# A change to a kernel

A Trainium2 kernel in raw Bass. Each change is traced through the code before it is run; then its result is given, and at the end why.

## The inputs

From the reference program:

~~~python
D_MODEL = 1024
BATCH = 1
SEQ = 128
DEPTH = 2
DEC_BATCH = 1
DEC_SEQ = 512
PAST_LEN = 128
GRID_W = 64
N_EVEN = (DEPTH + 1) // 2
N_ODD = DEPTH // 2
N_MOD = 6
RMS_EPS = 1e-6
ROPE_THETA = 10000.0
NEG_INF = -1e30
Q_BLOCK = 128
CONV_DIM = 512
CONV_W = 3
HEAD_DIM_B = 64
N_HEADS_B = 8
N_KV_B = 2
WINDOW = 128
BAND_BLOCK = 128
EVEN_IN = 3 * CONV_DIM + (N_HEADS_B + 2 * N_KV_B) * HEAD_DIM_B
EVEN_OUT = CONV_DIM + N_HEADS_B * HEAD_DIM_B
N_HEADS_C = 8
Q_LORA = 384
KV_LORA = 256
NOPE_C = 64
ROPE_C = 32
V_DIM_C = 64
MLA_SCALE = (NOPE_C + ROPE_C) ** -0.5
CHUNK = 128
N_GROUPS_D = 4
GROUP_DIM_D = 128
D_D = N_GROUPS_D * GROUP_DIM_D
ODD_IN = Q_LORA + KV_LORA + ROPE_C + 2 * D_D
ODD_OUT = N_HEADS_C * V_DIM_C + D_D
PEER_HEADS = 8
PEER_DK = 256
N_KEYS = 128
N_EXPERTS = N_KEYS * N_KEYS
PEER_TOPK = 16
PEER_BLOCK = 128
kernel_name = "hybrid_diffusion_prefix_step"
~~~

The reference program's inputs, by name, type and shape:

~~~text
x_prompt: float32 [1, 128, 1024]
x_sample: float32 [1, 512, 1024]
cache_attn_k: float32 [1, 1, 128, 2, 64]
cache_attn_v: float32 [1, 1, 128, 2, 64]
cache_mla_ckv: float32 [1, 1, 128, 256]
cache_mla_krope: float32 [1, 1, 128, 32]
c: float32 [1, 1024]
c_ctx: float32 [1024]
w_mod: float32 [2, 1024, 6144]
b_mod: float32 [2, 6144]
g_norm1: float32 [2, 1024]
g_norm2: float32 [2, 1024]
ev_w_in: float32 [1, 1024, 2304]
ev_conv_w: float32 [1, 3, 512]
ev_sink: float32 [1, 8]
ev_w_out: float32 [1, 1024, 1024]
od_w_in: float32 [1, 1024, 1696]
od_g_qnorm: float32 [1, 384]
od_w_uq: float32 [1, 384, 768]
od_g_kvnorm: float32 [1, 256]
od_w_ukv: float32 [1, 256, 1024]
od_g_sgu: float32 [1, 512]
od_w_spatial: float32 [1, 4, 128, 128]
od_b_spatial: float32 [1, 4, 128]
od_w_out: float32 [1, 1024, 1024]
peer_wq: float32 [2, 1024, 2048]
peer_subkeys: float32 [2, 8, 2, 128, 128]
peer_u: float32 [2, 16384, 1024]
peer_v: float32 [2, 16384, 1024]
g_final: float32 [1024]
~~~

## The kernel

This version passes the check below. Parts that the changes do not touch are left out, as marked.

~~~python
import concourse.bass as bass
from concourse import mybir
from contextlib import ExitStack
P = 128
D, KD = 1024, 8
NP_TOK, NL_TOK = 128, 512
T, NT = 640, 5
HALF = 320
NKEY, PICKS = 128, 128
NH = 8
EPS = 1e-6
SCALE_B, SCALE_C = 64.0 ** -0.5, 96.0 ** -0.5
SPLIT, FOUND = 8, 8
# ... lines 14 to 17 left out
    def add(layer, kind, n, made=1, size=1024, together=False):
# ... lines 19 to 41 left out
    slot, before, loads, had = [], [], [], {}
# ... lines 43 to 56 left out
def build(nc, a):
    F, R, U32, BF = mybir.dt.float32, mybir.dt.float32r, mybir.dt.uint32, mybir.dt.bfloat16
    ALU, ACT, AX = mybir.AluOpType, mybir.ActivationFunctionType, mybir.AxisListType
    ctx = ExitStack()
    with ctx:
# ... lines 62 to 65 left out
        def at(name, shape, off, dt=F):
            return nc.alloc_sbuf_tensor_at(name, shape, dt, offset=off)
# ... lines 68 to 116 left out
        work = end[0]
# ... lines 118 to 127 left out
        vv = at("vv", [P, NT, 512], work + 20480)
        vt1 = at("vt1", [P, 6, 512], work + 20480)
        cq = at("cq", [P, 3, T], work + 32768)
        ckv = at("ckv", [P, 2, T], work + 40448)
        ckv_old = at("ckv_old", [P, 2, P], work + 45568)
        kr = at("kr", [32, T], work + 46592)
        kr_rope = at("kr_rope", [32, 2, NL_TOK], work + 49152)
        p_sb = at("p_sb", [P, 2, T], work + 46592)
        pt1 = at("pt1", [P, T], work + 51712)
        ws_t = at("ws_t", [P, 4, P], work)
        b_s = at("b_s", [1, 4, P], work + 2048)
        g_sgu = at("g_sgu", [P, 512], work + 4096)
        cq_hi = at("cq_hi", [P, 3, T], act_at, R)
        cq_lo = at("cq_lo", [P, 3, T], act_at + 7680, R)
        ckv_hi = at("ckv_hi", [P, 2, 768], act_at + 15360, R)
        ckv_lo = at("ckv_lo", [P, 2, 768], act_at + 21504, R)
        k_head = at("k_head", [96, 2, 768], act_at + 27648)
        q_head = at("q_head", [96, 2, T], act_at + 33792)
        c_all = at("c_all", [P, 2, D], work + 54272)
        w_mod = at("w_mod", [P, BY_DVE, D], act_at)
        w_mod0 = at("w_mod0", [P, FIRST_MOD - BY_DVE, D], work)
        w_mod_b = at("w_mod_b", [P, 2, D], work + 36416)
        w_mod_d = [at(f"w_mod_d{i}", [P, D], (work + 49152, tmp_at)[i]) for i in range(2)]
        w_mod_c = at("w_mod_c", [P, 3, D], work + 20480)
        w_mod_v = [at(f"w_mod_v{i}", [P, D], act_at + 32768 + 4096 * i) for i in range(2)]
        w_mod_u = at("w_mod_u", [P, 4, D], work + 16384)
        unread_u = at("unread_u", [P, 2, D], work + 32768)
        unread = at("unread", [P, D], a_out_at)
        scores = at("scores", [P, NT, 16, NKEY], work)
        subk = at("subk", [P, 16, NKEY], work + 40960)
        cand = at("cand", [P, NH, 16, 16], work + 40960)
        top_v = at("top_v", [P, 16, 16], work + 49152)
        top_i = at("top_i", [P, 16, 16], work + 50176, U32)
        top_f = at("top_f", [P, 16, 16], work + 51200)
        best = at("best", [P, NH, 16], work + 52224)
        place = at("place", [P, NH, 16], work + 52736, U32)
        part_i = at("part_i", [P, NH, 16], work + 53248, U32)
        part_f = at("part_f", [P, NH, 16], work + 53760)
        gate_v = at("gate_v", [P, NT - 1, PICKS], work + 8192)
        spot_i = at("spot_i", [P, NT - 1, PICKS], work + 10240, U32)
        spot, repeated = at("spot", [P, PICKS], work + 49152), at("repeated", [P, PICKS], work + 49664)
        aside, some = at("aside", [P, PICKS], work + 50176), at("some", [P, PICKS], work + 50688)
        same, same_g = at("same", [P, 16 * 112], work + 40960), at("same_g", [P, 16 * 112], work + 16384)
        zeros = [at(f"zeros{l}", [P, NL_TOK], work + (34368, 54272)[l]) for l in range(2)]
        ag = at("ag", [P, 4, 2, NL_TOK], work)
        p_his = at("p_his", [P, SPLIT, NL_TOK], act_at, R)
        p_los = at("p_los", [P, SPLIT, NL_TOK], act_at + 16384, R)
        found = at("found", [P, FOUND, D], work + 16384)
        total = at("total", [P, D], a_out_at)
        unread_v = at("unread_v", [P, D], tmp_at)
        where = at("where", [P, 2, PICKS], work + 45056)
        where_i = at("where_i", [P, 2, PICKS], rope_at, U32)
        pick_act = at("pick_act", [P, PICKS], rope_at + 1024)
        part_now = at("part_now", [P, 8], rope_at + 1536)
        p_out = [at("p_out0", [P, 512], mask_at), at("p_out1", [P, 512], rope_at + 2048)]
        l_out = [at(f"l_out{i}", [P, NL_TOK], a_out_at + 2048 * i) for i in range(2)]
        gate_d = [nc.dram_tensor(f"gate_d{l}", (SPOTS + NL_TOK * PICKS, 1), F, kind="Internal").ap() for l in range(2)]
        gate_rows = [t[0:SPOTS].rearrange("(c p t) o -> c p (t o)", c=NKEY, p=P) for t in gate_d]
        act_p = [nc.dram_tensor(f"act_p{l}", (NKEY * P * NP_TOK, 1), F, kind="Internal").ap() for l in range(2)]
        act_p_rows = [t.rearrange("(t e) o -> t (e o)", t=NP_TOK) for t in act_p]
        acc = [ctx.enter_context(nc.psum_tensor(f"acc{i}", [P, 2, 512], F)) for i in range(2)]
        aux = [ctx.enter_context(nc.psum_tensor(f"aux{i}", [P, 2, 512], F)) for i in range(2)]
        const_in = sem("const_in")
        const1_in, cache_in, cache1_in = sem("const1_in"), sem("cache_in"), sem("cache1_in")
        raw_in = [sem(f"raw_in{i}") for i in range(SPLIT)]
        hi_done, lo_done, slot_ready = sem("hi_done"), sem("lo_done"), sem("slot_ready")
        made = sem("made")
        taken = [sem(f"taken{i}") for i in range(2)]
        mod_in = [sem(f"mod_in{i}") for i in range(FIRST_MOD)]
        mod_b_in = [sem(f"mod_b_in{i}") for i in range(2)]
        mod_d_in = [sem(f"mod_d_in{i}") for i in range(2)]
        mod_c_in = [sem(f"mod_c_in{i}") for i in range(3)]
        x_in, ones_in, c_cols_in, c_ready = sem("x_in"), sem("ones_in"), sem("c_cols_in"), sem("c_ready")
        mod_pe_used = sem("mod_pe_used")
        mod_used, silu_ready = sem("mod_used"), sem("silu_ready")
        mod_v_in = [sem(f"mod_v_in{i}") for i in range(2)]
        mod_u_in, mod_u_used = [sem(f"mod_u_in{i}") for i in range(4)], sem("mod_u_used")
        mod_v_used, mod_v_sum, c_in = sem("mod_v_used"), sem("mod_v_sum"), sem("c_in")
        dve_step, modulated = sem("dve_step"), sem("modulated")
        sq_ready, sq_used = sem("sq_ready"), sem("sq_used")
        var_ready, rstd_ready = sem("var_ready"), sem("rstd_ready")
        h_ready, hi_ready, lo_ready = sem("h_ready"), sem("hi_ready"), sem("lo_ready")
        rope_done, rope_applied = sem("rope_done"), sem("rope_applied")
        s_done, s_read = sem("s_done"), sem("s_read")
        neg_ready, e_ready, p_ready = sem("neg_ready"), sem("e_ready"), sem("p_ready")
        pt_done, pt_ready, pv_done, pv_read = sem("pt_done"), sem("pt_ready"), sem("pv_done"), sem("pv_read")
        state_out = sem("state_out")
        mix_done, mix_read, vv_ready = sem("mix_done"), sem("mix_read"), sem("vv_ready")
        conv_ready, ss_ready, ss_inv, ss_root = sem("conv_ready"), sem("ss_ready"), sem("ss_inv"), sem("ss_root")
        lat_norm, lat_hi, lat_lo, kr_ready = sem("lat_norm"), sem("lat_hi"), sem("lat_lo"), sem("kr_ready")
        sc_done, sc_read = sem("sc_done"), sem("sc_read")
        subk_in = sem("subk_in")
        shifted, exp_done, picks_ready = sem("shifted"), sem("exp_done"), sem("picks_ready")
        zero_ready, zero_out = sem("zero_ready"), [sem(f"zero_out{l}") for l in range(2)]
        spots_ready, spots_out = sem("spots_ready"), [sem(f"spots_out{t}") for t in range(NT - 1)]
        a_st = [sem(f"a_stored{i}") for i in range(2)]
        ag_in = [sem(f"ag_in{i}") for i in range(4)]
        p_made, p_hi, p_lo = sem("p_made"), sem("p_hi"), sem("p_lo")
        v_done, v_taken, v_sum = sem("v_done"), sem("v_taken"), sem("v_sum")
        hi_v, lo_v, where_ready = sem("hi_v"), sem("lo_v"), sem("where_ready")
        found_in = [sem(f"found_in{i}") for i in range(FOUND)]
        act_in = [sem(f"act_in{i}") for i in range(2)]
        made_p, taken_p = sem("made_p"), sem("taken_p")
        p_st = [sem(f"p_stored{i}") for i in range(2)]
        part_ready, added, total_turned = sem("part_ready"), sem("added"), sem("total_turned")
        y_ready, y_out = sem("y_ready"), sem("y_out")
        block = ctx.enter_context(nc.Block())
        N_CONST, N_CONST1 = 10, 5
        MODS_U = 16
        MODS_AT = 14 * SPLIT
        MODS_LATE = 8
        MODS_B, MODS_D, MODS_C = range(16, 26), range(26, 32), range(32, 40)
# ... lines 240 to 249 stand in the diff
        UM = {l: product_at(l, "u") for l in range(2)}
        IN = {l: product_at(l, "in") for l in range(2)}
        DZV = product_at(1, "dzv")
        UKV, HEAD = product_at(1, "ukv_v"), product_at(1, "head")
        UC = {l: chunk_at(l, "u") for l in range(2)}
        VC = {l: chunk_at(l, "v") for l in range(2)}
        A_ALL = (NKEY // 2, NKEY // 2)
        BODIES = NKEY // SPLIT
        NUNIT = NT * NH
        OCTETS = PICKS // 8
        FOURS = NKEY // GROUP
        V_BANKS = [(b, h) for b in ("aux1", "aux0", "acc0", "acc1") for h in range(2)]
        ADDS = [("latent", k) for k in range(4)] + [("prompt", k) for k in range(4)] + \
               [(side, k) for k in range(4, KD) for side in ("latent", "prompt")]
        SQ = [0, 8, 16, 24, 27, 29, 37]
        CONV_FIRST, CONV_EVERY = 2, 3
        MIXED_AT = [34, 35, 36, 37, 38, 39, 40]
        UNITS0 = [(j, s, b) for j in range(4) for s in range(2) for b in range(NT)]
        def local(b):
            lo, hi = max(1, b - 1), min(4, b + 1)
            return lo + 1, hi - lo + 1
        def key_tiles(b):
            return [1] if b == 0 else [0] + [local(b)[0] + c for c in range(local(b)[1])]
        def s_bank(u):
            return aux[0][:, u % 2, :]
        def conv_done(v):
            c = CONV_FIRST + v // CONV_EVERY
            return c if v >= 0 and v % CONV_EVERY == CONV_EVERY - 1 and c < 12 else None
        def keys_of(b):
            return P if b == 0 else P + local(b)[1] * P
        def halves(t):
            return t.rearrange("p (h t) -> p h t", h=2)
        def wait(eng, s, value):
            if not isinstance(value, int) or value > 0:
                eng.wait_ge(s, value)
        def has_taken(eng, m):
            eng.wait_ge(taken[m % 2], m // 2 + 1)
        def split_by_pool(n):
            return n + 1 - SPLIT_BOTH * CHUNKS[n][0]
        def input_by_both(l, c):
            return SPLIT_BOTH * l + c - LATE + 1
        def value_by_both(l, c):
            return SPLIT_BOTH * l + NKEY - LATE + c + 1
# ... lines 293 to 320 left out
        def _(sp):
            def load_chunk(n):
                if BEFORE[n] is not None:
# ... lines 324 to 333 left out
            for l in range(2):
# ... lines 335 to 373 left out
                with sp.Fori(1, MODS_AT // SPLIT if l == 0 else BODIES) as i:
# ... lines 375 to 413 left out
                with sp.Fori(1, BODIES) as i:
# ... lines 415 to 428 left out
        def _(pool):
# ... lines 430 to 438 left out
            def split_loop(l):
                first = UC[l]
                with pool.Fori(0, LATE // SPLIT) as i:
# ... lines 442 to 495 left out
        def _(pe):
# ... lines 497 to 537 left out
            def by_token(m, tiles, width, kt=KD, hi=a_hi, lo=a_lo, weights=None, ready=None):
# ... lines 539 to 542 left out
                if ready is not None:
                    order.sort(key=lambda jk: jk[1])
                for j, k in order:
                    if ready is not None and j == 0:
# ... lines 547 to 673 left out
            def experts(l):
                def latent_steps(m0, w, taken_value, split, split_value):
                    pe.wait_ge(split, split_value)
                    pe.wait_ge(taken[m0 % 2], taken_value)
                    for k in range(KD):
                        mm = linear_step(acc[0][:, m0 % 2, :], w, P, k, KD, a_hi, a_lo, slice(P, T))
                        if k == KD - 1:
                            mm.then_inc(made, 1)
                        yield
                def prompt_steps(g, first_slot, bank):
                    if l or not (isinstance(g, int) and g < 2):
                        pe.wait_ge(taken_p, FOURS * l + g - 1)
                    w, n = slice(first_slot, first_slot + GROUP), slice(0, P)
                    for k in range(KD):
                        wh, wl = w_hi[:, w, k * P:(k + 1) * P], w_lo[:, w, k * P:(k + 1) * P]
                        pe.matmul(acc[1][:, bank, :], a_hi[:, k, n], wh, start=(k == 0), stop=False)
                        pe.matmul(acc[1][:, bank, :], a_lo[:, k, n], wh, start=False, stop=False)
                        mm = pe.matmul(acc[1][:, bank, :], a_hi[:, k, n], wl, start=False, stop=(k == KD - 1))
                        if k == KD - 1:
                            mm.then_inc(made_p, 1)
                        yield
                def four_chunks(c, i, far, split, split_value):
                    for j in range(GROUP + 1):
                        if j < GROUP:
                            m0 = UM[l] + c + j
                            steps = latent_steps(m0, (c + j) % SPLIT, m0 // 2 + far // 2 * i, split,
                                                 split_value(c + j) + far * i)
                        else:
                            steps = prompt_steps(c // GROUP + far // GROUP * i, c % SPLIT, c // GROUP % 2)
                        for _ in steps:
                            pass
                def by_pool(c):
                    return split_by_pool(UC[l] + c)
                def by_both(c):
                    return input_by_both(l, c)
                def early(i):
                    for c in (0, GROUP):
                        four_chunks(c, i, SPLIT, lo_done, by_pool)
                def late(i):
                    for c in (LATE, LATE + GROUP):
                        four_chunks(c, i, SPLIT, lo_v, by_both)
# ... lines 715 to 722 stand in the diff
                    w = u
                    wh, wl = w_hi[:, w, dt * P:(dt + 1) * P], w_lo[:, w, dt * P:(dt + 1) * P]
                    pe.matmul(v_bank(dt), wh, p_his[:, u, :], start=start, stop=False)
                    pe.matmul(v_bank(dt), wh, p_los[:, u, :], start=False, stop=False)
                    return pe.matmul(v_bank(dt), wl, p_his[:, u, :], start=False, stop=stop)
                def chunk_ready(i, u):
                    pe.wait_ge(p_lo, NKEY * l + u + 1 + SPLIT * i)
                    pe.wait_ge(lo_v, value_by_both(l, u) + SPLIT * i)
                def values(i, first=False, past=SPLIT):
                    for u in range(past):
                        chunk_ready(i, u)
                        for dt in range(KD):
                            if first and u == 0 and dt == 0:
                                pe.wait_ge(sc_read, 16 * (l + 1))
                            if first and u == 0 and dt == 4:
                                for m in (UM[l] + NKEY - 2, UM[l] + NKEY - 1):
                                    has_taken(pe, m)
                            if first and u == 0 and dt == 6:
                                pe.wait_ge(taken_p, FOURS * (l + 1))
                            mm = value_step(dt, u, first and u == 0, False)
                        mm.then_inc(v_done, 1)
                values(0, first=True)
                with pe.Fori(1, BODIES - 1) as i:
                    values(i)
                values(BODIES - 1, past=GROUP)
                for u in range(GROUP, SPLIT):
                    chunk_ready(BODIES - 1, u)
                for dt in range(KD):
                    for u in range(GROUP, SPLIT):
                        mm = value_step(dt, u, False, u == SPLIT - 1)
                        if dt == KD - 1:
                            mm.then_inc(v_done, 1)
                    if dt < KD - 1:
                        mm.then_inc(v_sum, 1)
                    if dt == 3:
                        pe.wait_ge(added, PICKS * (l + 1))
                        pe.wait_ge(v_taken, 16 * l + 2)
                        for k in range(KD):
                            mm = pe.transpose(v_bank(k // 4)[:, k % 4 * P:(k % 4 + 1) * P],
# ... lines 762 to 867 left out
        def _(act):
# ... lines 869 to 937 left out
            def store_zeros(l, n):
# ... lines 939 to 941 left out
                act.dma_start(gate_rows[l][keys].rearrange("e p t -> p e t"),
                              zeros[l][:].unsqueeze(1).to_broadcast([P, NKEY // ZEROS, NL_TOK]))\
                   .then_inc(zero_out[l], 16)
            for u in range(NUNIT + 4):
# ... lines 946 to 961 left out
                if conv_done(u - 3) is not None:
# ... lines 963 to 975 left out
                        act.wait_ge(conv_ready, k + 1)
                    act.activation(a_hi[:, k, :], y[:, k, :], ACT.Copy).then_inc(hi_ready, 1)
            def out_and_route(l):
                act.wait_ge(pv_read, NUNIT * (l + 1))
                act.dma_start(subk[:], a["subk"][l]).then_inc(subk_in, 16)
                if l == 0:
                    act.wait_ge(conv_ready, 4)
                else:
                    act.wait_ge(mix_read, NT)
                act.wait_ge(made, OUT[l])
                for k in range(0 if l else KD - 1, KD):
                    act.activation(a_hi[:, k, :], y[:, k, :], ACT.Copy).then_inc(hi_ready, 1)
                if l == 0:
                    act.wait_ge(mod_used, MODS_D.stop - (FIRST_MOD - BY_DVE))
                squares(x, complete=lambda k: has_taken(act, OUT[l] + k))
                root()
                high(2 * l + 1)
                act.wait_ge(lo_ready, KD * (3 + 3 * l))
                for i in range(16):
                    m, n = WQ[l] + i, 16 * l + i
                    if i >= 2:
                        act.wait_ge(sc_done, n - 1)
                    take(m, halves(tmp[:, i % 2, :]), feature(m))
            def experts(l):
                def activation(slot, m0, made_value, stores, taken_value, c):
                    out = l_out[slot]
                    act.wait_ge(made, made_value)
                    wait(act, a_st[slot], 16 * stores)
                    act.activation(out[:], acc[0][:, m0 % 2, :], ACT.Gelu_apprx_tanh).then_inc(taken[m0 % 2], 1)
                    act.wait_ge(taken[m0 % 2], taken_value)
                    act.dma_start(a["act_s"][l, bass.ds(c, 1), :, P:T].rearrange("o p n -> (o p) n"), out[:])\
                       .then_inc(a_st[slot], 16)
                def prompt(g, k):
                    act.wait_ge(made_p, FOURS * l + g + 1)
                    if not (isinstance(g, int) and g < 2 and l == 0):
                        act.wait_ge(p_st[k], 16 * (FOURS // 2) * l + 8 * (g - k))
                    act.activation(p_out[k][:], acc[1][:, k, :], ACT.Gelu_apprx_tanh).then_inc(taken_p, 1)
                    act.wait_ge(taken_p, FOURS * l + g + 1)
                    act.dma_start(act_p_rows[l][:, bass.ds(4 * P * g, 4 * P)], p_out[k][:]).then_inc(p_st[k], 16)
# ... lines 1015 to 1023 stand in the diff
                        if splits:
                            for k in ((), (0,), (1,), (2, 3))[j]:
                                high_u(GROUP * (g + 1) + k, i)
                    prompt(g + 2 * i, g % 2)
                def exponentials(n):
                    act.wait_ge(shifted, NT * l + n + 1)
                    gate_in = picks[:, 2, ROUTED[n], :]
                    act.activation(gate_in, gate_in, ACT.Exp).then_inc(exp_done, 1)
                def bodies(first, past):
# ... lines 1033 to 1043 stand in the diff
                group(30, 0, True)
                def high_v(i, u):
                    slot = u
                    act.wait_ge(raw_in[slot], 16 * LOADS[VC[l] + u] + 16 * i)
                    act.activation(w_hi[:, slot, :], landing(slot), ACT.Copy).then_inc(hi_v, 1)
                def high_p(i, u):
                    n = NKEY * l + u + SPLIT * i
                    act.wait_ge(p_made, n + 1)
                    if isinstance(i, int) and i == 0:
                        act.wait_ge(made_p, FOURS * (l + 1))
                    else:
                        act.wait_ge(v_done, n - SPLIT + 1)
                    act.activation(p_his[:, u, :], ag[:, u % 4, 0, :], ACT.Copy).then_inc(p_hi, 1)
                for c in range(NKEY - GROUP, NKEY):
                    m0 = UM[l] + c
                    activation(c % 2, m0, m0 + 1, A_ALL[c % 2] * l + c // 2, m0 // 2 + 1, c)
                    if c in (NKEY - 3, NKEY - 2):
                        for u in range(2):
                            high_v(0, 2 * (c - NKEY + 3) + u)
                high_p(0, 0)
                prompt(FOURS - 1, 1)
                high_p(0, 1)
                for u in range(2, SPLIT):
                    if u >= 4:
                        high_v(0, u)
                    high_p(0, u)
                with act.Fori(1, BODIES) as i:
                    for u in range(SPLIT):
                        high_p(i, u)
                        high_v(i, u)
            out_and_route(0)
            experts(0)
            def x_complete(l):
                return lambda k: act.wait_ge(v_taken, 16 * l + ADDS.index(("prompt", k)) + 1)
            squares(x, complete=x_complete(0))
            for dst, name in ((perm, "perm1"), (rope, "rope1"), (ws_t, "ws_t"), (b_s, "b_s"), (g_sgu, "g_sgu")):
                act.dma_start(dst[:], a[name]).then_inc(const1_in, 16)
            root()
            for n in range(4):
# ... lines 1083 to 1176 left out
        def _(dve):
            steps = [0]
            def note(ins):
                ins.then_inc(dve_step, 1)
                steps[0] += 1
            def settle():
                dve.wait_ge(dve_step, steps[0])
            def step(ins):
                note(ins)
                settle()
# ... lines 1187 to 1205 left out
            def add_to_x(k, l, row, banks, free):
                parts = [(slice(0, P), banks[0][:, 0:P], 0), (slice(P, HALF), banks[0][:, P:HALF], 1),
                         (slice(HALF, T), banks[1][:, 0:HALF], 1)]
                for i, (cols, src, c) in enumerate(parts):
                    ins = dve.scalar_tensor_tensor(x[:, k, cols], src, mod[:, l, KD * row + k, c:c + 1],
                                                   x[:, k, cols], ALU.mult, ALU.add)
                    if i < 2:
                        note(ins)
                ins.then_inc(free, 1)
            def rotate(i, src, bank, cos_sin, mult_rows=P):
                t = rstd[0:mult_rows, 0:NL_TOK]
                dve.wait_ge(rope_done, i + 1)
                note(dve.tensor_tensor(t, bank, cos_sin[:, 1, :], ALU.mult))
# ... lines 1219 to 1229 left out
            def add_bias(l, first=0, past=48):
                step(dve.tensor_tensor(mod[:, l, first:past], mod[:, l, first:past],
                                       b_mod[:, l, first:past].unsqueeze(2).to_broadcast([P, past - first, 2]),
# ... lines 1233 to 1245 left out
            def gains(n):
                row = (1, 4)[n % 2]
                step(dve.scalar_tensor_tensor(gain[:, n], mod[:, n // 2, KD * row:KD * row + KD, :], 1.0,
                                              g_norm[:, n, :].unsqueeze(2).to_broadcast([P, KD, 2]),
# ... lines 1250 to 1268 left out
            def conv_in(j):
# ... lines 1270 to 1275 left out
                note(dve.tensor_tensor(u_pad[:, 1:129], bank[:, 0, 0:P], gate_c[:, 0:P], ALU.mult))
                note(dve.tensor_tensor(u_pad[:, 131:323], bank[:, 0, P:HALF], gate_c[:, P:HALF], ALU.mult))
# ... lines 1278 to 1285 left out
            def conv_out(j):
                has_taken(dve, IN[0] + 6 + 3 * j)
                note(dve.tensor_tensor(y[:, j, 0:P], y[:, j, 0:P], conv[:, 0:P], ALU.mult))
# ... lines 1289 to 1293 left out
            for u in range(NUNIT + 3):
# ... lines 1295 to 1304 left out
                if u < NUNIT:
# ... lines 1306 to 1311 left out
                    if b > 0:
                        note(ins)
                        skip = P * (local(b)[0] - b)
                        ins = dve.scalar_tensor_tensor(s_sb[:, u % 4, P:n], s_bank(u)[:, P:n], SCALE_B,
# ... lines 1316 to 1318 left out
                    step(dve.reduce_max(st[:, 0:1], s_sb[:, u % 4, 0:n], AX.X))
                    dve.tensor_scalar(st[:, 1:2], st[:, 0:1], sink[:, hd:hd + 1], -1.0, ALU.max, ALU.mult)\
                       .then_inc(neg_ready, 1)
                for after, piece in enumerate((conv_in, conv_sum, conv_out)):
                    c = conv_done(u - 4 - after)
                    if c is not None and c % 3 == 2:
# ... lines 1325 to 1328 left out
            def out_and_route(l):
# ... lines 1330 to 1338 left out
                for k in range(KD):
                    m = OUT[l] + k
                    dve.wait_ge(made, m + 1)
                    add_to_x(k, l, 2, (acc[m % 2][:, 0, :], acc[m % 2][:, 1, :]), taken[m % 2])
                    if l == 0 and k + 2 < len(MODS_C):
                        modulate_c(k + 2)
                if l == 0:
                    add_bias(0, MODS_C.start, MODS_C.stop)
                gains(2 * l + 1)
                variance()
                normed(s + 1)
                if l == 0:
                    dve.wait_ge(zero_out[0], 16 * ZEROS)
                for i in range(16):
                    n = 16 * l + i
                    dve.wait_ge(sc_done, n + 1)
                    note(dve.tensor_copy(scores[:, 0:4, i, :],
                                         aux[n % 2][:, 0, :].rearrange("p (t k) -> p t k", t=4)))
                    dve.tensor_copy(scores[:, 4, i, :], aux[n % 2][:, 1, 0:P]).then_inc(sc_read, 1)
                dve.wait_ge(sc_read, 16 * (l + 1))
            def top16(heads, values, indices, data, spend):
                for half in range(2):
                    r = slice(8 * half, 8 * half + 8)
                    for h in range(heads):
                        note(dve.max(values[:, h, r], data(h)))
                    settle()
                    spend()
                    for h in range(heads):
                        note(dve.max_index(indices[:, h, r], values[:, h, r], data(h)))
                    settle()
                    spend()
                    if half == 0:
                        for h in range(heads):
                            note(dve.match_replace(data(h), values[:, h, r], data(h), NEG))
                        settle()
                        spend()
            def low_u(l, c):
                dve.wait_ge(hi_v, input_by_both(l, c))
                dve.tensor_tensor(w_lo[:, c % SPLIT, :], landing(c % SPLIT), w_hi[:, c % SPLIT, :].bitcast(F),
# ... lines 1378 to 1394 stand in the diff
                    top16(16, top_v, top_i, data, lambda: spend(3.9))
                    step(dve.tensor_copy(top_f[:], top_i[:]))
                    side = [v[:].rearrange("p (h s) k -> p h s k", s=2) for v in (top_v, top_f)]
                    step(dve.tensor_tensor(cand[:], side[0][:, :, 0, :].unsqueeze(3).to_broadcast(four),
                                           side[0][:, :, 1, :].unsqueeze(2).to_broadcast(four), ALU.add))
                    spend(2.5)
                    top16(NH, best, place, lambda h: cand[:, h].rearrange("p i j -> p (i j)"), lambda: spend(3.1))
                    for s, (amount, op) in enumerate(((4, ALU.logical_shift_right), (15, ALU.bitwise_and))):
                        step(dve.tensor_scalar(part_i[:], place[:], amount, None, op))
                        step(dve.tensor_copy(part_f[:], part_i[:]))
                        step(dve.tensor_tensor(cand[:], part_f[:].unsqueeze(3).to_broadcast(four),
                                               iota[:, 0:16].unsqueeze(1).unsqueeze(1).to_broadcast(four),
                                               ALU.is_equal))
                        spend(3.1)
                        step(dve.tensor_tensor(cand[:], cand[:],
                                               side[1][:, :, s, :].unsqueeze(2).to_broadcast(four), ALU.mult))
                        step(dve.tensor_reduce(picks[:, s, t, :].rearrange("p (h k) -> p h k", h=NH), cand[:],
                                               AX.X, ALU.add))
                        spend(4.6)
                    gate = picks[:, 2, t, :].rearrange("p (h k) -> p h k", h=NH)
                    dve.tensor_tensor(gate, best[:], best[:, :, 0:1].to_broadcast([P, NH, 16]),
                                      ALU.subtract).then_inc(shifted, 1)
                    dve.wait_ge(shifted, NT * l + ROUTED.index(t) + 1)
                    spend(0.3)
                def share(t):
                    lows_to(EXP_AT[ROUTED.index(t)])
                    dve.wait_ge(exp_done, NT * l + ROUTED.index(t) + 1)
                    every = picks[:, 2, t, :].rearrange("p (h k) -> p h k", h=NH)
                    sums = best[:, :, 0]
                    step(dve.tensor_reduce(sums, every, AX.X, ALU.add))
                    step(dve.reciprocal(sums, sums))
                    step(dve.tensor_tensor(every, every, sums.unsqueeze(2).to_broadcast([P, NH, 16]), ALU.mult))
                def place_gates(t):
                    share(t)
                    expert, gate, total = some[:], picks[:, 2, t, :], gate_v[:, t - 1, :]
                    note(dve.tensor_copy(total, gate))
                    note(dve.memset(repeated[:], 0.0))
                    step(dve.scalar_tensor_tensor(expert, picks[:, 1, t, :], float(P), picks[:, 0, t, :],
                                                  ALU.mult, ALU.add))
                    spend(1.5)
                    for h in range(1, NH):
                        n = 16 * h
                        k, pairs, cost = slice(n, n + 16), [P, 16, n], 0.28 * h + 0.2
                        eq = same[:, 0:16 * n].rearrange("p (k j) -> p k j", k=16)
                        eq_g = same_g[:, 0:16 * n].rearrange("p (k j) -> p k j", k=16)
                        step(dve.tensor_tensor(eq, expert[:, k].unsqueeze(2).to_broadcast(pairs),
                                               expert[:, 0:n].unsqueeze(1).to_broadcast(pairs), ALU.is_equal))
                        spend(cost)
                        note(dve.tensor_tensor(eq_g, eq, gate[:, 0:n].unsqueeze(1).to_broadcast(pairs), ALU.mult))
                        step(dve.tensor_reduce(spot[:, 0:n], eq.rearrange("p k j -> p j k"), AX.X, ALU.max))
                        spend(2 * cost)
                        note(dve.tensor_tensor(repeated[:, 0:n], repeated[:, 0:n], spot[:, 0:n], ALU.max))
                        step(dve.tensor_reduce(aside[:, 0:16], eq_g, AX.X, ALU.add))
                        step(dve.tensor_tensor(total[:, k], total[:, k], aside[:, 0:16], ALU.add))
                        spend(cost + 0.4)
                    note(dve.tensor_scalar(spot[:], expert, float(NL_TOK), tokens[:, t - 1:t], ALU.mult, ALU.add))
                    step(dve.tensor_scalar(aside[:], iota[:], asides[:, t - 1:t], None, ALU.add))
                    step(dve.tensor_tensor(aside[:], aside[:], spot[:], ALU.subtract))
                    step(dve.tensor_tensor(aside[:], aside[:], repeated[:], ALU.mult))
                    step(dve.tensor_tensor(spot[:], spot[:], aside[:], ALU.add))
# ... lines 1455 to 1470 stand in the diff
                    dve.wait_ge(mod_u_in[t % 4], 16 * (t // 4 + 1))
                    wait(dve, mod_u_used, t)
                    for c in range(2):
                        ins = dve.tensor_tensor_reduce(out=unread_u[:, c, :], in0=w_mod_u[:, t % 4, :],
                                                       in1=c_all[:, c, :], scale=1.0, scalar=0.0, op0=ALU.mult,
                                                       op1=ALU.add, accum_out=row[:, c:c + 1])
                    ins.then_inc(mod_u_used, 1)
                for c in range(lows[0], NKEY):
                    if l == 0 and c >= MODS_AT:
                        modulate_u(c - MODS_AT)
                    low_u(l, c)
                if l == 0:
                    for t in range(NKEY - MODS_AT, MODS_LATE + MODS_U):
                        modulate_u(t)
                    dve.wait_ge(mod_u_used, MODS_LATE + MODS_U)
                    add_bias(0, 40, 48)
                step(dve.scalar_tensor_tensor(where[:, 0, :], picks[:, 1, 0, :], float(P), picks[:, 0, 0, :],
                                              ALU.mult, ALU.add))
                step(dve.tensor_scalar(where[:, 1, :], where[:, 0, :], tok[:, 0:1], None, ALU.add))
                if l:
                    step(dve.tensor_scalar(where[:, 0, :], where[:, 0, :], float(NKEY * P), None, ALU.add))
                dve.tensor_copy(where_i[:], where[:]).then_inc(where_ready, 1)
            def experts(l):
                def form(i, k):
                    n = NKEY * l + k + SPLIT * i
                    dve.wait_ge(ag_in[k % 4], 32 * (32 * l + k // 4 + 1) + 64 * i)
                    dve.tensor_tensor(ag[:, k % 4, 0, :], ag[:, k % 4, 0, :], ag[:, k % 4, 1, :], ALU.mult)\
                       .then_inc(p_made, 1)
                def low_p(i, k):
                    n = NKEY * l + k + SPLIT * i
                    dve.wait_ge(p_hi, n + 1)
                    dve.tensor_tensor(p_los[:, k, :], ag[:, k % 4, 0, :], p_his[:, k, :].bitcast(F), ALU.subtract)\
                       .then_inc(p_lo, 1)
                def modulate_v(i, s):
                    dve.wait_ge(mod_v_in[s], 16 + 16 * i)
                    for c in range(2):
                        wait(dve, mod_v_sum, 2 * s + c + 4 * i)
                        dve.tensor_tensor_reduce(out=unread_v[:], in0=w_mod_v[s][:], in1=c_all[:, c, :], scale=1.0,
                                                 scalar=0.0, op0=ALU.mult, op1=ALU.add,
# ... lines 1510 to 1536 left out
                def chunk(i, u, q=None, half=0, first=False):
# ... lines 1538 to 1540 left out
                    if q is not None:
# ... lines 1542 to 1561 left out
                with dve.Fori(1, BODIES) as i:
# ... lines 1563 to 1604 left out
            for n in range(NT):
# ... lines 1606 to 1614 left out
                for src, cols in parts:
                    ins = dve.tensor_tensor(lo[:, k, cols], src, hi[:, k, cols].bitcast(F), ALU.subtract)
                    if cols.stop < parts[-1][1].stop:
                        note(ins)
# ... lines 1619 to 1621 left out
            for i in range(2):
                note(dve.tensor_copy(k_head[64:96, i, 0:P], kr[:, 0:P]))
                ins = dve.tensor_copy(k_head[64:96, i, 2 * P:768], kr[:, P:T])
                if i == 0:
                    note(ins)
# ... lines 1627 to 1631 left out
            for u in range(NUNIT + 2):
# ... lines 1633 to 1642 left out
                if u < NUNIT:
                    n, st = (P if u % NT == 0 else T), stat[:, u % 2, :]
                    dve.wait_ge(s_done, NUNIT + u + 1)
                    step(dve.reduce_max(st[:, 0:1], flat0[u % 2][:, 0:n], AX.X))
# ... lines 1647 to 1741 left out
    data = layout({n: _np.asarray(v) for n, v in inputs.items()})
# ... lines 1743 to 1759 left out
~~~

## The check

Each version is built for the chip and then run in the instruction-level simulator with its race detector on. The run must end, and the outputs must be finite and agree with the reference within bounds. A version can fail by a data race, a semaphore race, a deadlock, NaN or inf, wrong values, a read of memory that it has not written, or a refusal by the build. The simulator fills memory that was never written with NaN and refuses most reads of bytes that still belong to an earlier tile.

## Change 1, to the kernel above

~~~diff
--- before.py
+++ after.py
@@ -240,10 +240,10 @@
         B_BESIDE, D_BESIDE = range(1, 6), (8, 9, 11, 12, 14, 16)
         C_BESIDE = {25: (0, 5), 26: (5, 6), 27: (6, 7), 28: (7, 8)}
         D_AT = (4, 10, 12, 19, 21, 28)
-        LATE = 24
+        LATE = SPLIT
         SPLIT_BOTH = NKEY - LATE + NKEY
         ROUTED = (1, 2, 3, 4, 0)
-        EXP_AT = (12, 24, 40, 56, 72)
+        EXP_AT = (10, 32, 56, 80, 104)
         ZEROS = 16
         OUT = {l: product_at(l, "out") for l in range(2)}
         WQ = {l: product_at(l, "wq") for l in range(2)}
@@ -715,8 +715,6 @@
                 for m in (UM[l] - 2, UM[l] - 1):
                     has_taken(pe, m)
                 early(0)
-                with pe.Fori(1, LATE // SPLIT) as i:
-                    early(i)
                 with pe.Fori(0, (NKEY - LATE) // SPLIT) as i:
                     late(i)
                 def value_step(dt, u, start, stop):
@@ -1015,9 +1013,11 @@
                 def high_u(c, i):
                     act.wait_ge(raw_in[c % SPLIT], 16 * LOADS[UC[l] + c % SPLIT] + 16 * (c // SPLIT) + 16 * i)
                     act.activation(w_hi[:, c % SPLIT, :], landing(c % SPLIT), ACT.Copy).then_inc(hi_v, 1)
-                def group(g, i, splits):
+                def group(g, i, splits, exp_at=None):
                     for j in range(GROUP):
                         c = GROUP * g + j
+                        if c == exp_at:
+                            exponentials(0)
                         m0 = UM[l] + c
                         activation(c % 2, m0, m0 + 1 + SPLIT * i, A_ALL[c % 2] * l + c // 2 + 4 * i,
                                    m0 // 2 + 1 + 4 * i, SPLIT * i + c)
@@ -1033,11 +1033,9 @@
                     with act.Fori(0, past - first) as i:
                         for g in (2 * first, 2 * first + 1):
                             group(g, i, True)
-                for g in range(3):
-                    group(g, 0, False)
-                exponentials(0)
-                for g in range(3, 6):
-                    group(g, 0, g == 5)
+                for g in range(4):
+                    group(g, 0, g > 0, EXP_AT[0])
+                bodies(2, EXP_AT[1] // SPLIT)
                 for n in range(1, NT):
                     exponentials(n)
                     bodies(EXP_AT[n] // SPLIT, EXP_AT[n + 1] // SPLIT if n < NT - 1 else BODIES - 1)
@@ -1378,17 +1376,16 @@
                                   ALU.subtract).then_inc(lo_v, 1)
             def route(l):
                 four = [P, NH, 16, 16]
-                lows, spent = [LATE], [None]
+                lows, spent = [LATE], [-35.0]
                 def lows_to(past):
                     while lows[0] < past:
                         low_u(l, lows[0])
                         lows[0] += 1
                 def spend(us):
-                    if spent[0] is not None:
-                        spent[0] += us
-                        while spent[0] > 5.3:
-                            spent[0] -= 5.3
-                            lows_to(min(lows[0] + 1, NKEY))
+                    spent[0] += us
+                    while spent[0] > 5.3:
+                        spent[0] -= 5.3
+                        lows_to(min(lows[0] + 1, NKEY))
                 def route_tile(t):
                     def data(h):
                         return scores[:, t, h, :]
@@ -1455,16 +1452,10 @@
                     dve.tensor_copy(spot_i[:, t - 1, :], spot[:]).then_inc(spots_ready, 1)
                     dve.wait_ge(spots_ready, (NT - 1) * l + t)
                     spend(1.5)
-                route_tile(1)
-                route_tile(2)
-                place_gates(1)
-                spent[0] = 0.0
-                route_tile(3)
-                place_gates(2)
-                route_tile(4)
-                place_gates(3)
+                for t in range(1, NT):
+                    route_tile(t)
+                    place_gates(t)
                 route_tile(0)
-                place_gates(4)
                 share(0)
                 def modulate_u(t):
                     row = mod[:, 0, 40 + t] if t < MODS_LATE else mod[:, 1, t - MODS_LATE]
~~~

### Trace

1. The diff, hunk by hunk.
- Hunk 1: `LATE` 24 to 8, so `SPLIT_BOTH` goes from 232 to 248; `EXP_AT` becomes (10, 32, 56, 80, 104). Touches every `hi_v` and `lo_v` threshold, and layer 1's `lo_done` thresholds.
- Hunk 2: PE loses the `early(i)` loop; `late` runs 15 trips from chunk 8.
- Hunk 3: `group` gains `exp_at` and calls `exponentials(0)` before chunk `exp_at`; touches `shifted`, `exp_done`, `picks`.
- Hunk 4: ACT runs groups 0 to 3 statically, splitting from group 1, then `bodies(2, 4)`.
- Hunk 5: DVE `spent` starts at -35.0 and always counts; `lows` starts at 8.
- Hunk 6: DVE order becomes route, place per tile; then `route_tile(0)`, `share(0)`.

2. PE coverage. The `late` loop has (128 - 24) // 8 = 13 trips before and 15 after. `for c in (LATE, LATE + GROUP)` with far = 8 gives GROUP = 4, agreeing with `group(30, 0, True)` and `FOURS - 1` = 31. `early(0)` does chunks 0 to 7, waiting `lo_done`. `late(0)` does 8 to 15, `late(14)` does 120 to 127. The removed loop takes with it only the waits of chunks 8 to 23, which `late` now makes on `lo_v`. Chunk c waits `lo_v >= 248*l + c - 7`: chunk 8 needs 1, chunk 127 needs 120, and `value_by_both(0, 0)` = 121 follows on. The count is continuous.

3. Pool. `with pool.Fori(0, LATE // SPLIT)` now makes one trip of eight chunks. `split_by_pool(n)` subtracts `SPLIT_BOTH` per layer, so layer 1's thresholds follow the new constant. The loop body and `load_chunk`'s slot-reuse waits are left out.

4. ACT `hi_v` count. A splitting group g runs `high_u(GROUP * (g + 1) + k, i)`, k = 0 after j = 1, k = 1 after j = 2, k = 2, 3 after j = 3. Before, group 5 first split chunk 24 = `LATE`. Now `g > 0` makes group 1 split 8 to 11, group 2 12 to 15, group 3 16 to 19. `bodies(2, 4)` runs groups 4, 5 at i = 0, 1: chunks 16 to 31, splitting 20 to 35. Then `bodies(4, 7)`, `(7, 10)`, `(10, 13)`, `(13, 15)` cover chunks 32 to 119; group 30 splits 124 to 127. Chunks 8 to 127 are each split once, in order, so chunk c is increment c - 7, equal to `input_by_both(0, c)`. `raw_in` uses `c // SPLIT` and adds `16 * i`, matching for c = 8 (one load past the first).

5. Does `high_u(8)` overwrite `w_hi` slot 0 while PE still reads it? Slot 0 is read by latent chunk 0 and prompt group 0. `high_u(8)` comes after the activation of chunk 5, which waits `made >= m0 + 1`; PE issues prompt group 0 before chunk 4, and the Trainium skill, "TensorE: Matmul & The Clock Gate", states that matmuls start and end in program order. `prompt(0, 0)` has also waited `made_p >= 1`. `low_u(l, 8)` writes `w_lo` only after `hi_v >= 1`, which inherits that order. Pool's earlier write of the slot precedes PE's read through `lo_done`. Both writes are ordered.

6. ACT against DVE at `exponentials(0)`. ACT stops before chunk 10 for `shifted >= 1`, having needed PE through chunk 9, so lows 8, 9, and having split up to chunk 11 (group 2's first `high_u` follows j = 1, chunk 9, giving chunk 12 too). So DVE must not ask for a low above 12 before the first `shifted`. Spending in one `route_tile`: six calls of 3.9 = 23.4, 2.5, six of 3.1 = 18.6, 2 x 7.7 = 15.4; total 59.9 before `shifted`. From -35: 24.9, four lows (24.9 - 21.2 = 3.7): chunks 8 to 11. Low 11 needs `high_u(11)`, after activation 7, which depends on Pool only. `share(1)` runs `lows_to(10)`, already met, and waits `exp_done >= 1`; ACT reaches chunk 10 since lows 8, 9 exist. No cycle forms here.

7. Later tiles. `place_gates` spends 1.5, then per h 4 x cost + 0.4 with cost sum 0.28 x 28 + 1.4 = 9.24, so 39.76, then 1.5: 42.76. ACT stops at chunk E having split up to E + 3 and needing lows below E.
- Tile 2, E = 32: total 25.2 + 42.76 + 59.9 = 127.86, 24 lows, chunks 8 to 31. Highest asked is 31, under 35. `lows_to(32)` is met.
- Tile 3, E = 56: one period adds 102.96; 230.82 gives 43 lows, up to chunk 50; `lows_to(56)` adds 51 to 55 before the `exp_done` wait.
- Tile 4, E = 80: remainder 2.92 + 0.3 + 102.66 = 105.88, 19 lows, up to 74; `lows_to(80)` fills in.
- Tile 0, E = 104: remainder 5.18 + 102.96 = 108.14, 20 lows, 80 to 99; `lows_to(104)` fills in.
Every low is reachable before the stop, and each stop is released by a `shifted` that DVE issues without needing later highs. `ROUTED` (1, 2, 3, 4, 0) matches the new order, so `shifted` and `exp_done` values 1 to 5 name the right tiles.

8. Tail. After `share(0)`, `range(lows[0], NKEY)` starts at 104; `MODS_AT` = 112 lies above it, so `modulate_u(0)` to `(15)` all run in the loop, and t continues from 16. The `mod_u_used` chain has no gap. `w_mod_u` (work + 16384) overlies `same_g`, whose last use, `place_gates(4)`, is now earlier than before; the SP load's wait is left out.

9. Aliases under the new DVE order. `same_g` takes work + 16384 to 23552; scores tile t takes 8192 bytes from work + 8192t, so it overlies tile 2 (16384 to 24576). `gate_v` (8192 to 10240) and `spot_i` (10240 to 12288) overlie tile 1. The passing order ran `route_tile(2)` before `place_gates(1)`. The new loop runs `place_gates(1)` first. Does it destroy tile 2's scores before they are read?

10. Following it. `eq_g = same_g[:, 0:16 * n]`, n = 16h, is written by `dve.tensor_tensor(eq_g, eq, gate..., ALU.mult)`; at h = 7 that is 1792 floats, 7168 bytes, rows i = 0 to 13 of `scores[:, 2]` (512 bytes each). Scores are written only in `out_and_route`, before `route`; no printed line rewrites them. `route_tile(2)` then runs `dve.max(values[:, h, r], data(h))` on `scores[:, 2, h, :]`. For h = 0 to 13 it reads bytes last written under the name `same_g`: zeros and gate shares. The accesses are ordered: the write is `note`d, the next `step` settles `dve_step`, so the race detector has nothing. The values are finite. Tiles 1, 3, 4, 0 are intact: tile 1 is routed before `gate_v` is written, and `same`, `spot`, `aside` start at work + 40960, past the scores.

11. Consequences. Tile 2's picks come from mostly tied zero rows. Indices stay within 0 to 127 if `max_index` finds each value; behaviour on ties the Trainium skill does not say. 128 tokens get wrong experts and gates in both layers.

12. Forecast. Semaphore counts and the ACT, DVE, PE cycle close. The overwrite in step 10 happens on every schedule. The read is made under the name `scores` of bytes that `same_g` took over, the case of memory holding another tile's data, and it precedes any output comparison. The run should stop at the first `dve.max` of `route_tile(2)` in layer 0; should fixed-offset tensors escape that ownership check, wrong values follow instead.

Verdict before the run: it reads memory that it has not written, or goes out of bounds (chance of passing: 3 in 100).

### Result

The version read memory that it had not written, or went out of bounds.

~~~text
RuntimeError: Attempt to read data for sbuf tensor scores_118 (id: 76) accessed memory that's potentially conflicting with
  - same_g_135 (line 67, 
~~~

## Trying a fix

Steps 9 and 10 found this fault: the cut message's scores_118 (id 76) is tile 2's source, same_g_135 the scratch laid over it; line 67 belongs to same_g_135. Repair: route tile 2 before place_gates(1). Moving same_g needs 7168 free bytes, and tile 1 leaves 4096.

~~~diff
--- before.py
+++ after.py
@@ -1453,8 +1453,8 @@
                     dve.wait_ge(spots_ready, (NT - 1) * l + t)
                     spend(1.5)
+                route_tile(1)
                 for t in range(1, NT):
-                    route_tile(t)
+                    route_tile(ROUTED[t])
                     place_gates(t)
-                route_tile(0)
                 share(0)
                 def modulate_u(t):
~~~

Tile 2 is read before same_g is written, while early splitting, spending and EXP_AT stay. Before shifted reaches 2, 3, 4 and 5, spending asks for lows up to 23, 42, 61 and 81; ACT can have split through 35, 59, 83 and 107. No cycle forms there. Tile 0 is routed before place_gates(4), as in the passing version. The remaining risk is a left-out SP or Pool wait unsuited to LATE = 8, hidden by the first failure. Chance of passing: 82 in 100.

The patched version passed the check.

The run confirms that the reordering removes the refused read and that no left-out wait blocks it; it was not run on a chip. The patch cures the fault. It gives up the change's route-then-place order per tile and returns to the passing order. The forecast's "lows up to 23, 42, 61 and 81" is false: `top16` spends five times, giving 20, 38, 56 and 74. Its SP or Pool risk was a guess.

## Why change 1 failed

The message, read with the check's description, gives the rule: most reads through one fixed-offset tensor, this `dve.max` among them, are refused where another has since taken the bytes. In the passing kernel `route_tile(2)` ran before `place_gates(1)`, so those rows were finished with when the scratch was first written.

By the code a chip would be harmed too (not run): 14 of tile 2's 16 score rows would hold zeros and gate shares when the experts are picked.

The trace in hindsight. Steps 9 and 10 decided it. One sentence of step 10 is false: "Scores are written only in `out_and_route`". `dve.match_replace` in `top16` also writes `data(h)` in place, but on tile 2 it comes after the first `dve.max` and restores nothing.

Step 6 is false: "six calls of 3.9 = 23.4", "six of 3.1". `top16` spends five times, so 19.5 and 15.5, total 52.9; three lows, chunks 8 to 10, not "four lows".

Step 7 inherits this. The period is 95.96, not "102.96". In the failing version's order tile 2 totals 113.86, 21 lows, chunks 8 to 28, so "`lows_to(32)` is met" is false; it adds 29 to 31. Later tiles reach chunks 49, 73 and 97, not 50, 74 and 99. By the code no cycle forms with these numbers either; the run stopped too early to test that order.

Steps 3 and 8 rested on left-out lines. The patched version's pass clears step 3 and the `mod_u_used` chain of step 8 in the simulator. It clears the overlap of `w_mod_u` with `same_g` only for the patched order, where `place_gates(4)` again follows `route_tile(0)`. Step 11's wrong picks: not run.

To carry over. When a change reorders stages that use tensors placed at fixed offsets, compute the byte range of each tensor written by the stage moved earlier and check it against the data that later stages have still to read.
